# A change to a kernel

A Trainium2 kernel in Tile. Each change is traced through the code before it is run; then its result is given, and at the end why.

## The inputs

From the reference program:

~~~python
D_MODEL = 1024
BATCH = 1
SEQ = 2048
DEPTH = 1
CHUNK = 64
D_MIX = D_MODEL
N_GROUPS = 4
GROUP_W = D_MIX // N_GROUPS
HEAD_DIM = 64
FOX_HEADS = GROUP_W // HEAD_DIM
FOX_DH = HEAD_DIM
Q_BLOCK = 128
FOX_BIAS_INIT = 2.0
GDN_HEADS = GROUP_W // HEAD_DIM
GDN_DK = HEAD_DIM
GDN_DV = HEAD_DIM
GDN_CONV = 4
HG_HEADS = GROUP_W // HEAD_DIM
HG_DK = HEAD_DIM
HG_DV = HEAD_DIM
HG_KW = HG_HEADS * HG_DK
GLA_HEADS = GROUP_W // HEAD_DIM
GLA_DV = HEAD_DIM
GLA_DK = HEAD_DIM // 2
GLA_KW = GLA_HEADS * GLA_DK
GLA_RANK = 16
GLA_NORM = 16.0
LA_BLOCK = 16
D_FF = ((8 * D_MODEL // 3 + 255) // 256) * 256
FFN_CONV = 3
EPS = 1e-6
IN_SIZES = (
    3 * GROUP_W, FOX_HEADS,
    3 * GROUP_W, GDN_HEADS, GDN_HEADS, GROUP_W,
    HG_KW, HG_KW, GROUP_W, GROUP_W,
    2 * GLA_KW, GROUP_W, GLA_RANK, GROUP_W,
)
IN_COLS = sum(IN_SIZES)
kernel_name = 'hybrid_fox_gdn_hgrn2_gla_convffn'
_drawn_inputs = setup_inputs
def setup_inputs(seed: int = 0) -> dict:
    key = jax.random.key(seed)
    ks = jax.random.split(key, 24)
    f32 = jnp.float32
    def nrm(k, shape, scale):
        return scale * jax.random.normal(k, shape, f32)
    def gain(k, n):
        return 1.0 + 0.1 * jax.random.normal(k, (DEPTH, n), f32)
    dt = jnp.exp(jax.random.uniform(ks[8], (DEPTH, GDN_HEADS), f32, jnp.log(1e-3), jnp.log(1e-1)))
    return {
        'x': nrm(ks[0], (BATCH, SEQ, D_MODEL), 1.0),
        'norm1_g': gain(ks[1], D_MODEL),
        'w_in': nrm(ks[2], (DEPTH, D_MODEL, IN_COLS), D_MODEL ** -0.5),
        'fox_qn_g': gain(ks[3], FOX_DH),
        'fox_kn_g': gain(ks[4], FOX_DH),
        'fox_b_f': FOX_BIAS_INIT + nrm(ks[5], (DEPTH, FOX_HEADS), 0.1),
        'fox_on_g': gain(ks[6], FOX_DH),
        'gdn_conv_w': nrm(ks[7], (DEPTH, GDN_CONV, 3 * GROUP_W), GDN_CONV ** -0.5),
        'gdn_a_log': jnp.log(jax.random.uniform(ks[9], (DEPTH, GDN_HEADS), f32, 1.0, 16.0)),
        'gdn_dt_bias': dt + jnp.log(-jnp.expm1(-dt)),
        'gdn_on_g': gain(ks[10], GDN_DV),
        'hg_lb': nrm(ks[11], (DEPTH, HG_KW), 0.1),
        'hg_on_g': gain(ks[12], HG_DV),
        'gla_w_gk': nrm(ks[13], (DEPTH, GLA_RANK, GLA_KW), GLA_RANK ** -0.5),
        'gla_b_gk': nrm(ks[14], (DEPTH, GLA_KW), 0.1),
        'gla_on_g': gain(ks[15], GLA_DV),
        'w_out': nrm(ks[16], (DEPTH, D_MIX, D_MODEL), D_MIX ** -0.5),
        'norm2_g': gain(ks[17], D_MODEL),
        'w_up': nrm(ks[18], (DEPTH, D_MODEL, 2 * D_FF), D_MODEL ** -0.5),
        'ffn_conv_w': nrm(ks[19], (DEPTH, FFN_CONV, 2 * D_FF), FFN_CONV ** -0.5),
        'ffn_conv_b': nrm(ks[20], (DEPTH, 2 * D_FF), 0.02),
        'w_down': nrm(ks[21], (DEPTH, D_FF, D_MODEL), D_FF ** -0.5),
    }
def setup_inputs(seed=0):
    import zlib
    import numpy as np
    out = dict(_drawn_inputs(seed))
    spreads = {}
    factors = {'fox_b_f': 34.64, 'gla_b_gk': 4.799, 'ffn_conv_b': 4.508}
    for name, (base, spread) in spreads.items():
        noise = np.random.default_rng([zlib.crc32(name.encode()), seed]).standard_normal(out[name].shape)
        drawn = base * np.exp(spread * noise) if base else spread * noise
        out[name] = jnp.asarray(drawn.astype(out[name].dtype))
    for name, factor in factors.items():
        out[name] = (out[name] * factor).astype(out[name].dtype)
    return out
~~~

## The kernel

This version passes the check below. Parts that the changes do not touch are left out, as marked.

~~~python
from contextlib import ExitStack
from itertools import islice
import numpy as np
import concourse.bass as bass
import concourse.tile as tile
from concourse import mybir
from concourse._compat import with_exitstack
F32 = mybir.dt.float32
F32R = mybir.dt.float32r
U8 = mybir.dt.uint8
AF = mybir.ActivationFunctionType
ALU = mybir.AluOpType
AX = mybir.AxisListType
PSUM = bass.MemoryType.PSUM
DRAM = bass.MemoryType.DRAM
S = 2048
D = 1024
KT = D // 128
DFF = 2816
NF = DFF // 128
NB = 4
TB = 512
EPS = 1e-6
BIG = 2.0 ** 60
NEG = -1e30
AHEAD = 20000
N_DENSE, UP_CUT = 26, 16
AT_GDN, AT_HG, AT_GLA, PACE_FOX = (8, 0.8), (15, 1.1), (15, 1.35), 0.8e-3
V_STEPS, OUT_DELAY = 1, 3
PACE_FOX2, AT_OUT = 1.0, 0
FOX_A = 9
FM_SMALL, FM_FQ, FM_FK, FM_GQ, FM_GK, FM_GV, FM_GZ = 0, 1, 3, 5, 7, 9, 11
FM_HQ, FM_HF, FM_HG, FM_LQ, FM_LK, FM_LG = 13, 15, 17, 19, 20, 21
N_FM = 23
P_G, P_HF, P_HQ, P_LQ, P_LK, P_GATE, N_P = 0, 6, 8, 10, 11, 12, 18
TM_FV, TM_HI, TM_LV = 0, 1, 2
C_G1, C_G2, C_CONV, C_QN, C_KN, C_FON, C_GON, C_HON, C_LON = 0, 8, 16, 40, 41, 42, 43, 44, 45
C_LB, C_LBIAS, C_SBIAS, C_ALOG, C_SIGN = 46, 48, 49, 50, 51
N_COLS = 52
K_BLK2, K_STRICT, K_INCL, K_M16, K_M32, K_SCAN, K_DIAG = 0, 128, 192, 256, 320, 384, 896
N_CST = 1024
LV = (1, 2, 4, 8, 16)
def f32(ap):
    return ap.bitcast(F32)
class Stream:
    def __init__(self, runs, at, period, pace):
        self.runs, self.at, self.period, self.pace, self.start = runs, at, period, pace, at
    def step(self):
        size = next(self.runs[0], self)
        if size is not self:
            self.at += self.pace * (size or 1)
            return
        self.runs = self.runs[1:]
        self.start += self.period
        self.at = max(self.at, self.start)
def weave(streams, leads=None):
    while any(s.runs for s in leads or streams):
        min((s for s in streams if s.runs), key=lambda s: s.at).step()
class Kernel:
    def __init__(self, ctx, tc, ins, out, dbg=None):
        self.ctx, self.tc, self.nc, self.i, self.out = ctx, tc, tc.nc, ins, out
        self.dbg = dbg or {}
        self.h2, self.cols_tok, self.acc = [None] * NB, [None] * NB, [None] * NB
        self.fox_done, self.fox_early = 0, ExitStack()
    def pool(self, ctx, name, bufs, **k):
        return ctx.enter_context(self.tc.tile_pool(name=name, bufs=bufs, **k))
    def w4(self, *shape, dt=F32):
        return self.p4.tile([128, *shape], dt, name="w4")
    def w2(self, *shape, dt=F32):
        return self.p2.tile([128, *(shape or (TB,))], dt, name="w2")
    def wl(self, *shape):
        return self.pl.tile([128, *shape], F32, name="wl")
    def wx(self, *shape):
        return self.px.tile([128, *shape], F32, name="wx")
    def wt(self, *shape):
        return self.pt.tile([128, *(shape or (TB,))], F32, name="wt")
    def wg(self, *shape):
        return self.pg.tile([128, *(shape or (TB,))], F32, name="wg")
    def dump(self, name, ap):
        if name in self.dbg:
            self.nc.sync.dma_start(out=self.dbg[name], in_=ap)
    def mm3(self, ps, w_hi, w_lo, x_hi, x_lo, start, stop):
        mm = self.nc.tensor.matmul
        mm(ps, w_hi, x_hi, start=start, stop=False)
        mm(ps, w_hi, x_lo, start=False, stop=False)
        mm(ps, w_lo, x_hi, start=False, stop=stop)
    def rsqrt(self, out, in_, scale):
        act = self.nc.scalar.activation
        act(out=out, in_=in_, func=AF.Ln, scale=scale, bias=self.eps[:out.shape[0]])
        act(out=out, in_=out, func=AF.Exp, scale=-0.5)
    def silu(self, out, y, tmp, gain):
        nc = self.nc
        nc.scalar.activation(out=tmp, in_=y, func=AF.Exp, scale=-1.0)
        nc.vector.tensor_scalar(out=tmp, in0=tmp, scalar1=BIG, scalar2=1.0, op0=ALU.min, op1=ALU.add)
        nc.scalar.activation(out=tmp, in_=tmp, func=AF.Ln)
        nc.scalar.activation(out=tmp, in_=tmp, func=AF.Exp, scale=-1.0)
        nc.vector.scalar_tensor_tensor(out=out, in0=y, scalar=gain, in1=tmp, op0=ALU.mult, op1=ALU.mult)
    def log1p_exp_neg_abs(self, out, z, e, w):
        nc = self.nc
        nc.scalar.activation(out=e, in_=z, func=AF.Abs)
        nc.scalar.activation(out=e, in_=e, func=AF.Exp, scale=-1.0)
        nc.vector.tensor_scalar(out=w, in0=e, scalar1=1.0, scalar2=None, op0=ALU.add)
        nc.scalar.activation(out=out, in_=w, func=AF.Ln)
        nc.vector.scalar_tensor_tensor(out=w, in0=w, scalar=1.0, in1=e, op0=ALU.subtract, op1=ALU.subtract)
        nc.vector.tensor_tensor(out=out, in0=out, in1=w, op=ALU.subtract)
    def constants(self):
        nc, pool = self.nc, self.const
        self.eps = pool.tile([128, 1], F32, name="eps")
        nc.vector.memset(self.eps, EPS)
        self.ident = pool.tile([128, 128], F32, name="ident")
        nc.sync.dma_start(out=self.ident, in_=self.i["ident"])
        self.ones = pool.tile([128, 128], F32, name="ones")
        nc.vector.memset(self.ones, 1.0)
        self.cols = pool.tile([128, N_COLS], F32, name="cols")
        nc.sync.dma_start(out=self.cols, in_=self.i["cols"])
    def col(self, c, rows=slice(0, 128)):
        return self.cols[rows, c:c + 1]
    def head_norm(self, small, o, on, n, sq):
        nc = self.nc
        nc.scalar.activation(out=sq, in_=o, func=AF.Square)
        ss = small.tile([128, n * 4], F32, name="nss")
        nc.vector.tensor_reduce(out=ss, in_=sq.rearrange("p (g e) -> p g e", e=64), axis=AX.X, op=ALU.add)
        self.rsqrt(ss, ss, 1.0 / 64)
        nc.vector.tensor_tensor(
            out=on.rearrange("p (g e) -> p g e", e=64), in0=o.rearrange("p (g e) -> p g e", e=64),
            in1=ss[:, :, None].broadcast_to([128, n * 4, 64]), op=ALU.mult)
    def phase_mix(self):
# ... lines 128 to 130 left out
        with mixers as ctx:
# ... lines 132 to 143 left out
            cst = self.cst_p.tile([128, N_CST], F32, name="cst")
            nc.sync.dma_start(out=cst, in_=self.i["cst"])
            self.cst = cst
            self.lvmask = self.cst_p.tile([128, 5, 128], U8, name="lvmask")
# ... lines 148 to 150 left out
            self.wgk = self.cst_p.tile([16, 128], F32, name="wgk")
# ... lines 152 to 165 left out
    def k(self, c, n):
        return self.cst[:, c:c + n]
    def chunk_scan(self, out, x):
        for c in range(4):
            s = slice(c * 128, c * 128 + 128)
            self.nc.vector.tensor_tensor_scan(out=out[:, s], data0=self.ones, data1=x[:, s], initial=0.0,
                                              op0=ALU.mult, op1=ALU.add)
    def mix_state(self):
        nc, p = self.nc, self.cst_p
        self.nega = p.tile([128, 1], F32, name="nega")
        nc.scalar.activation(out=self.nega, in_=self.col(C_ALOG), func=AF.Exp)
        self.sbias = p.tile([128, 1], F32, name="sbias")
        nc.vector.tensor_tensor(out=self.sbias, in0=self.col(C_SBIAS), in1=self.col(C_SIGN), op=ALU.mult)
        lb = p.tile([128, 2], F32, name="lb")
        e = p.tile([128, 2], F32, name="lb_e")
        nc.vector.tensor_tensor(out=e, in0=self.cols[:, C_LB:C_LB + 2], in1=self.cols[:, C_LB:C_LB + 2], op=ALU.subtract)
        nc.scalar.activation(out=e, in_=e, func=AF.Exp)
        r = p.tile([128, 2], F32, name="lb_r")
# ... lines 184 to 186 left out
        self.lb_1m = p.tile([128, 2], F32, name="lb_1m")
        nc.vector.tensor_scalar(out=self.lb_1m, in0=lb, scalar1=-1.0, scalar2=1.0, op0=ALU.mult, op1=ALU.add)
        self.lb_l1m = p.tile([128, 2], F32, name="lb_l1m")
        nc.vector.tensor_scalar(out=self.lb_l1m, in0=self.lb_1m, scalar1=2.0 ** -63, scalar2=None, op0=ALU.max)
        nc.scalar.activation(out=self.lb_l1m, in_=self.lb_l1m, func=AF.Ln)
        self.lb_ln = p.tile([128, 2], F32, name="lb_ln")
        nc.vector.tensor_scalar(out=self.lb_ln, in0=lb, scalar1=2.0 ** -63, scalar2=None, op0=ALU.max)
        nc.scalar.activation(out=self.lb_ln, in_=self.lb_ln, func=AF.Ln)
        z = p.tile([128, 2], F32, name="lb_z")
        nc.vector.tensor_scalar(out=z, in0=lb, scalar1=0.0, scalar2=-1e38, op0=ALU.is_le, op1=ALU.mult)
        nc.vector.tensor_tensor(out=self.lb_ln, in0=self.lb_ln, in1=z, op=ALU.add)
        self.gS = p.tile([128, 2, 128], F32, name="gS")
        self.hS = p.tile([128, 2, 128], F32, name="hS")
        self.lS = p.tile([128, 1, 256], F32, name="lS")
        self.AT = [p.tile([128, 3 - nt, 4, 128], F32, name=f"AT{nt}") for nt in (1, 2)]
        for t in (self.gS, self.hS, self.lS, *self.AT):
            nc.gpsimd.memset(t, 0.0)
        self.carry = p.tile([128, 1], F32, name="carry")
        nc.vector.memset(self.carry, 0.0)
    def block_stats(self, b):
        nc = self.nc
        s2 = self.sm.tile([128, 4, 2], F32, name="xs2")
        for tt in range(4):
            rows = slice(b * TB + tt * 128, b * TB + (tt + 1) * 128)
            for n in range(2):
                with self.first():
                    xt = self.wp.tile([128, TB], F32, name="w_raw", bufs=2)
                    nc.sync.dma_start(out=xt, in_=self.i["x"][rows, n * TB:(n + 1) * TB])
                    nc.scalar.activation(out=xt, in_=xt, func=AF.Square, accum_out=s2[:, tt, n:n + 1])
                yield
        ss = self.sm.tile([128, 4], F32, name="xss")
        nc.vector.tensor_reduce(out=ss, in_=s2, axis=AX.X, op=ALU.add)
        self.rsqrt(ss, ss, 1.0 / D)
        ps = self.ps.tile([128, TB], F32, name="ps")
        for tt in range(4):
            nc.tensor.matmul(ps[:, tt * 128:(tt + 1) * 128], ss[:, tt:tt + 1].broadcast_to([128, 128]), self.ident,
                             start=True, stop=True)
        self.rr = self.hp.tile([128, TB], F32, name="rr")
        nc.scalar.copy(out=self.rr, in_=ps)
        yield
    def first_block(self):
        nc = self.nc
        ps = self.ps.tile([128, TB], F32, name="ps")
        xs = []
        for k in range(KT):
            if k % 2 == 0:
                x2 = self.wl(2, TB)
                nc.sync.dma_start(out=x2, in_=self.i["xT"][k:k + 2, :, 0:TB].rearrange("k p t -> p k t"))
            xs.append(x2[:, k % 2])
            sq = self.w2()
            nc.scalar.activation(out=sq, in_=xs[k], func=AF.Square)
            if k == 0:
                acc = sq
            else:
                nc.vector.tensor_tensor(out=acc, in0=acc, in1=sq, op=ALU.add)
        nc.tensor.matmul(ps, self.ones, acc, start=True, stop=True)
        self.rr = self.hp.tile([128, TB], F32, name="rr")
        self.rsqrt(self.rr, ps, 1.0 / D)
        return xs
    def block_h(self, b, xs=None):
        nc = self.nc
        rr = self.rr
        self.h_hi, self.h_lo = [], []
        for k in range(KT):
            if xs:
                xk = xs[k]
            else:
                xk = self.w2()
                nc.sync.dma_start(out=xk, in_=self.i["xT"][k, :, b * TB:(b + 1) * TB])
            nc.vector.tensor_tensor(out=xk, in0=xk, in1=rr, op=ALU.mult)
            hi = self.hp.tile([128, TB], F32R, name=f"h_hi{k}")
            lo = self.hp.tile([128, TB], F32R, name=f"h_lo{k}")
            g = self.col(C_G1 + k)
            nc.scalar.activation(out=hi, in_=xk, func=AF.Copy, scale=g)
            nc.vector.scalar_tensor_tensor(out=lo, in0=xk, scalar=g, in1=f32(hi), op0=ALU.mult, op1=ALU.subtract)
            self.h_hi.append(hi)
            self.h_lo.append(lo)
    def split(self, hi, lo, src):
        self.nc.scalar.copy(out=hi, in_=src)
        self.nc.vector.tensor_tensor(out=lo, in0=src, in1=f32(hi), op=ALU.subtract)
    def first(self):
        return self.tc.high_priority(offset=AHEAD)
    def load_half(self, src):
        with self.first():
            raw = self.wp.tile([128, TB], F32, name="w_raw", bufs=2)
            self.nc.sync.dma_start(out=raw, in_=src)
            hi = self.wp.tile([128, TB], F32R, name="w_hi")
            lo = self.wp.tile([128, TB], F32R, name="w_lo")
            self.split(hi, lo, raw)
        return hi, lo
    def load_w(self, src):
        parts = [self.load_half(src[:, n * TB:(n + 1) * TB]) for n in range(2)]
        return lambda k, w: tuple(t[:, k % 4 * 128:k % 4 * 128 + 128] for t in parts[k // 4])
    def proj_fm(self, t):
        w = self.load_w(self.i["w_fm"][t])
        ps = self.ps_mm.tile([128, TB], F32, name="ps_mm")
        for k in range(KT):
            self.mm3(ps, *w(k, 128), self.h_hi[k], self.h_lo[k], k == 0, k == KT - 1)
        return ps
    def proj_tm(self, t, consume):
        mm = self.nc.tensor.matmul
        ps = [self.ps_mm.tile([128, 2, 256], F32, name="ps_mm") for _ in range(2)]
        for kk in range(4):
            hi, lo = self.load_half(self.i["w_tm"][t, kk])
            for tt in range(4):
                o = ps[tt // 2][:, tt % 2]
                ts = slice(tt * 128, (tt + 1) * 128)
                for k in (2 * kk, 2 * kk + 1):
                    s = slice(k % 2 * 256, k % 2 * 256 + 256)
                    mm(o, self.h_hi[k][:, ts], hi[:, s], start=(k == 0 and tt % 2 == 0), stop=False,
                       skip_group_check=True)
                    mm(o, self.h_hi[k][:, ts], lo[:, s], start=False, stop=False, skip_group_check=True)
                    mm(o, self.h_lo[k][:, ts], hi[:, s], start=False, stop=(k == KT - 1), skip_group_check=True)
        for tt in range(4):
            consume(tt, ps[tt // 2][:, tt % 2])
    def in_proj(self, b):
        nc = self.nc
        bs = slice(b * TB, (b + 1) * TB)
        with self.first():
            self.block_h(b, self.first_block() if b == 0 else None)
            self.small_gates(b)
        stats = self.block_stats(b + 1) if b < NB - 1 else iter(())
        def put(t, slot, scale=None, gate=None):
            next(stats, None)
            ps = self.proj_fm(t)
            with self.first():
                o = self.w2()
                if gate is not None:
                    tmp = self.w2()
                    self.silu(o, ps, tmp, gate)
                elif scale is not None:
                    nc.scalar.activation(out=o, in_=ps, func=AF.Copy, scale=scale)
                else:
                    nc.scalar.copy(out=o, in_=ps)
                nc.sync.dma_start(out=self.p_scr[slot, :, bs], in_=o)
        def put_v(t, w):
            def consume(tt, ps):
                with self.first():
                    o = self.w2(256)
                    nc.scalar.copy(out=o, in_=ps)
                    nc.sync.dma_start(out=self.lv_scr[w, b, :, tt], in_=o)
            self.proj_tm(t, consume)
        yield
        for j in range(6):
            put(FM_GQ + j, P_G + j)
            yield
        for j in range(2):
            put(FM_HF + j, P_HF + j)
            yield
        for j in range(2):
            put(FM_HQ + j, P_HQ + j, gate=0.125)
            yield
        put_v(TM_HI, 0)
        yield
        put(FM_LQ, P_LQ, scale=32.0 ** -0.5)
        yield
        put(FM_LK, P_LK)
        yield
        put_v(TM_LV, 1)
        yield
        fox = self.group_fox(b)
        for n, (t, c) in enumerate(((FM_GZ, C_GON), (FM_HG, C_HON), (FM_LG, C_LON))):
            for j in range(2):
                if n + j:
                    next(fox)
                    yield
                put(t + j, P_GATE + 2 * n + j, gate=self.col(c))
                yield
        assert next(fox, self) is self
    def small_gates(self, b):
        nc = self.nc
        ps = self.proj_fm(FM_SMALL)
        z = self.wg()
        nc.scalar.activation(out=z, in_=ps, func=AF.Identity, scale=self.col(C_SIGN), bias=self.sbias)
        nc.sync.dma_start(out=self.gk_scr[b], in_=z[0:16, :])
        e = self.wg()
        w = self.wg()
        ls = self.wg()
        self.log1p_exp_neg_abs(ls, z, e, w)
        nc.vector.scalar_tensor_tensor(out=ls, in0=z, scalar=0.0, in1=ls, op0=ALU.min, op1=ALU.subtract)
        nc.vector.tensor_scalar(out=w, in0=ls, scalar1=self.nega, scalar2=None, op0=ALU.mult)
        G = z
        nc.vector.tensor_tensor_scan(out=G, data0=self.k(K_SCAN, TB), data1=w, initial=self.carry, op0=ALU.mult,
                                     op1=ALU.add)
        nc.vector.tensor_copy(out=self.carry, in_=G[:, TB - 1:TB])
        nc.sync.dma_start(out=self.c_scr[b], in_=G[32:36, :])
        nc.sync.dma_start(out=self.g_scr[b, 0], in_=G[96:100, :])
        nc.sync.dma_start(out=self.g_scr[b, 1], in_=ls[64:68, :])
        cols = self.cols_tok[b] = self.sm.tile([128, 2, 4, 4], F32, name="cols_tok")
        for w, (t, r) in enumerate(((G, 96), (ls, 64))):
            ps = self.ps.tile([128, TB], F32, name="ps")
            for tt in range(4):
                nc.tensor.transpose(ps[:, tt * 128:(tt + 1) * 128], t[:, tt * 128:(tt + 1) * 128], self.ident)
            cv = ps.rearrange("p (i r) -> p r i", r=128)[:, r:r + 4]
            if w == 0:
                nc.vector.tensor_copy(out=cols[:, w], in_=cv)
            else:
                nc.scalar.activation(out=cols[:, w], in_=cv, func=AF.Exp)
    def group_gdn(self, b):
        nc, gd = self.nc, self.gd
        bs = slice(b * TB, (b + 1) * TB)
        Gs, beta = self.cols_tok[b][:, 0], self.cols_tok[b][:, 1]
        ys = []
        for part in range(3):
            y = self.w4(2, TB)
            for t in range(2):
                j = part * 2 + t
                w = lambda i: self.col(C_CONV + j * 4 + i)
                raw = gd.tile([128, TB + 3], F32, name="g_raw", bufs=2)
                if b == 0:
                    nc.vector.memset(raw[:, 0:3], 0.0)
                    nc.sync.dma_start(out=raw[:, 3:], in_=self.p_scr[P_G + j, :, bs])
                else:
                    nc.sync.dma_start(out=raw, in_=self.p_scr[P_G + j, :, b * TB - 3:(b + 1) * TB])
                nc.scalar.activation(out=y[:, t], in_=raw[:, 0:TB], func=AF.Copy, scale=w(0))
                for i in range(1, 4):
                    nc.vector.scalar_tensor_tensor(out=y[:, t], in0=raw[:, i:i + TB], scalar=w(i), in1=y[:, t],
# ... lines 404 to 424 left out
        for part in range(2):
# ... lines 426 to 428 left out
            for t in range(2):
                ps = self.ps.tile([128, TB], F32, name="ps")
# ... lines 431 to 442 left out
        al = self.sm.tile([128, 2, 8], F32, name="g_al")
# ... lines 444 to 455 left out
        glast = self.sm.tile([128, 16], F32, name="glast")
# ... lines 457 to 468 left out
        for i in (0, 2):
            for hh in range(2):
                r = slice(hh * 64, hh * 64 + 64)
                ps = self.ps.tile([128, 2, 2, 128], F32, name="ps")
# ... lines 473 to 481 left out
        N, A = flat(Rb), Rg
        kout = self.w4(4, 256)
        vb = self.w4(4, 256)
        for i in range(4):
            ps = self.ps.tile([128, 2, 256], F32, name="ps")
# ... lines 487 to 495 left out
        D16 = gd.tile([128, 16, 16], F32, name="D16")
# ... lines 497 to 502 left out
        X16 = gd.tile([128, 16, 16], F32, name="X16")
        nc.gpsimd.memset(X16, 0.0)
        nc.gpsimd.memset(X16.rearrange("p a b -> p (a b)")[:, 0:256:17], 1.0)
        tmp = gd.tile([128, 256], F32, name="x16t")
# ... lines 507 to 514 left out
        Y16 = gd.tile([128, 16, 16], F32, name="Y16")
# ... lines 516 to 527 left out
        X, Y, Z = X16f, Y16f, self.w4(16, 64)
        def prod(lhs, rhs, g):
            ps = self.ps.tile([128, 8, 64], F32, name="ps")
            for half in range(2):
                r = slice(half * 64, half * 64 + 64)
                for n in range(8):
                    nc.tensor.matmul(ps[r, n, :], lhs[r, g * 8 + n, :], rhs[r, g * 8 + n, :], start=True, stop=True)
            return ps
# ... lines 536 to 543 left out
        Z = self.w4(16, 32)
        ps = self.ps.tile([128, 16, 32], F32, name="ps")
# ... lines 546 to 552 left out
        ps = self.ps.tile([128, 16, 32], F32, name="ps")
# ... lines 554 to 562 left out
        for c in range(8):
# ... lines 564 to 566 left out
            psA = self.ps.tile([128, TB], F32, name="ps")
# ... lines 568 to 570 left out
            R = self.ch.tile([128, 256], F32, name="g_R")
            nc.vector.tensor_tensor(out=R[p], in0=vb[p, i], in1=psA[p, 0:256], op=ALU.subtract)
            psV = self.ps.tile([128, TB], F32, name="ps")
# ... lines 574 to 576 left out
            vn = self.ch.tile([128, 256], F32, name="g_vn")
            nc.scalar.copy(out=vn[p], in_=psV[p, 0:256])
            psS = self.ps.tile([128, TB], F32, name="ps")
# ... lines 580 to 594 left out
    def lin_attn(self, b, nt, q, k, G, v, S_bd, o_tile):
# ... lines 596 to 602 left out
        for c in range(4):
            if c * 128 % span == 0:
                s0 = c * 128
                Gp, kp, qp = (t[:, :, s0:s0 + span] for t in (G, k, q))
                for h in (64, 32, 16, 8, 4, 2, 1):
                    X = self.wx(nt, span)
# ... lines 609 to 625 left out
                al = self.sm.tile([128, nt, n], F32, name="al")
# ... lines 627 to 630 left out
            def rows(h):
                return slice((h % per) * dk, (h % per) * dk + dk)
            def at(t, h, cc, lo, n):
                o0 = cc * 128 - s0 + lo
                return t[rows(h), h // per, o0:o0 + n]
            if nt == 2 or c % 2 == 0:
                ATg = self.AT[nt - 1]
                ATs = [ATg[:, u] for u in range(3 - nt)]
                for g in range(per):
                    p = self.ps2.tile([128, TB], F32, name="ps2")
# ... lines 641 to 652 left out
                    acc = self.ch.tile([128, 64], F32, name="l_acc")
# ... lines 654 to 658 left out
                    AT = ATs[0].rearrange("p (u g) t -> p u g t", g=2)[:, :, g] if nt == 2 else None
# ... lines 660 to 671 left out
            AT = ATs[c % len(ATs)]
            po = self.psl.tile([128, TB], F32, name="psl")
# ... lines 674 to 681 left out
            pt = self.psl.tile([128, TB], F32, name="psl")
            for t in range(nt):
                nc.tensor.transpose(pt[:, t * 128:t * 128 + 128], ko[:, t, cl:cl + 128], self.ident)
            kT = self.ch.tile([128, 256], F32, name="l_kT")
            nc.scalar.copy(out=kT[:, :nt * 128], in_=pt[:, :nt * 128])
            pu = self.psl.tile([128, TB], F32, name="psl")
# ... lines 688 to 697 left out
    def finish(self, b, o, base, sq, swapped):
# ... lines 699 to 702 left out
        for a in range(2):
            gate = new()
            nc.sync.dma_start(out=gate, in_=self.p_scr[P_GATE + base + a, :, b * TB:(b + 1) * TB])
            ps = (self.ps if swapped else self.psl).tile([128, TB], F32, name="ps" if swapped else "psl")
            for i in range(4):
# ... lines 708 to 710 left out
            if swapped:
                v3 = lambda t: t.rearrange("p (i f r) -> p i f r", f=2, r=64)
                for half in range(2):
                    nc.vector.tensor_tensor(out=v3(oT)[:, :, half], in0=v3(ps)[:, :, 1 - half],
                                            in1=v3(gate)[:, :, half], op=ALU.mult)
            else:
                nc.vector.tensor_tensor(out=oT, in0=ps, in1=gate, op=ALU.mult)
            nc.sync.dma_start(out=self.o_scr[base + a, :, b * TB:(b + 1) * TB], in_=oT)
    def group_hg(self, b):
        nc = self.nc
        bs = slice(b * TB, (b + 1) * TB)
        q, k, G = self.wl(2, TB), self.wl(2, TB), self.wl(2, TB)
        nc.sync.dma_start(out=q, in_=self.p_scr[P_HQ:P_HQ + 2, :, bs].rearrange("j p t -> p j t"))
        for j in range(2):
            z, e, w, l = (self.wt() for _ in range(4))
            nc.sync.dma_start(out=z, in_=self.p_scr[P_HF + j, :, bs])
            self.log1p_exp_neg_abs(l, z, e, w)
            nc.vector.scalar_tensor_tensor(out=e, in0=z, scalar=0.0, in1=l, op0=ALU.min, op1=ALU.subtract)
            nc.vector.scalar_tensor_tensor(out=w, in0=z, scalar=0.0, in1=l, op0=ALU.max, op1=ALU.add)
            nc.scalar.activation(out=w, in_=w, func=AF.Exp, scale=-1.0)
            nc.vector.tensor_scalar(out=k[:, j], in0=w, scalar1=self.lb_1m[:, j:j + 1], scalar2=None, op0=ALU.mult)
            l1m, ln = self.lb_l1m[:, j:j + 1], self.lb_ln[:, j:j + 1]
# ... lines 733 to 739 left out
            yield
        v = self.wl(4, 256)
        nc.sync.dma_start(out=v, in_=self.lv_scr[0, b])
        yield from self.lin_attn(b, 2, q, k, G, v, self.hS, G)
        self.finish(b, G, 2, self.wl(4 * 256), False)
    def group_gla(self, b):
        nc = self.nc
        bs = slice(b * TB, (b + 1) * TB)
        qk = self.wl(2, TB)
        nc.sync.dma_start(out=qk, in_=self.p_scr[P_LQ:P_LQ + 2, :, bs].rearrange("j p t -> p j t"))
        G = self.pt.tile([128, 1, TB], F32, name="gla_G", bufs=1)
        gk, z, e, w, l = (self.wt() for _ in range(5))
        nc.sync.dma_start(out=gk[0:16], in_=self.gk_scr[b])
        ps = self.psl.tile([128, TB], F32, name="psl")
        nc.tensor.matmul(ps, self.wgk, gk[0:16], start=True, stop=True)
        nc.scalar.activation(out=z, in_=ps, func=AF.Identity, bias=self.col(C_LBIAS))
        self.log1p_exp_neg_abs(l, z, e, w)
        nc.vector.scalar_tensor_tensor(out=e, in0=z, scalar=0.0, in1=l, op0=ALU.min, op1=ALU.subtract)
        nc.vector.tensor_scalar(out=e, in0=e, scalar1=1.0 / 16, scalar2=None, op0=ALU.mult)
        self.chunk_scan(G[:, 0], e)
        v = self.wl(4, 256)
        nc.sync.dma_start(out=v, in_=self.lv_scr[1, b])
        yield
        yield from self.lin_attn(b, 1, qk[:, 0:1], qk[:, 1:2], G, v, self.lS, qk)
        self.finish(b, qk, 4, self.wl(4 * 256), False)
    def group_fox(self, b):
        nc = self.nc
        bs = slice(b * TB, (b + 1) * TB)
        for j in range(4):
            ps = self.proj_fm(FM_FQ + j)
            t, f = self.w2(), self.w2()
            hi, lo = self.w2(dt=F32R), self.w2(dt=F32R)
            sq = f32(lo)
            with self.first():
                nc.scalar.copy(out=t, in_=ps)
                nc.scalar.activation(out=sq, in_=t, func=AF.Square)
            yield
            p2 = self.ps_mm.tile([128, TB], F32, name="ps_mm")
            nc.tensor.matmul(p2, self.k(K_BLK2, 128), sq, start=True, stop=True)
            with self.first():
                self.rsqrt(f, p2, 1.0 / 64)
                nc.vector.scalar_tensor_tensor(out=t, in0=t, scalar=0.125 if j < 2 else 1.0, in1=f, op0=ALU.mult,
                                               op1=ALU.mult)
                g = self.col(C_QN if j < 2 else C_KN)
                nc.scalar.activation(out=hi, in_=t, func=AF.Copy, scale=g)
                nc.vector.scalar_tensor_tensor(out=lo, in0=t, scalar=g, in1=f32(hi), op0=ALU.mult, op1=ALU.subtract)
                nc.sync.dma_start(out=self.qk_scr[0, j, :, bs], in_=f32(hi))
                nc.sync.dma_start(out=self.qk_scr[1, j, :, bs], in_=f32(lo))
        def v_out(tt, ps):
            with self.first():
                t = self.w2(4, 2, 64, dt=F32R)
                pv = ps.rearrange("p (h e) -> p h e", e=64)
                nc.scalar.copy(out=t[:, :, 0], in_=pv)
                nc.vector.tensor_tensor(out=t[:, :, 1], in0=pv, in1=f32(t[:, :, 0]), op=ALU.subtract)
                nc.sync.dma_start(out=self.v_scr[b * 4 + tt], in_=f32(t))
        self.proj_tm(TM_FV, v_out)
        yield
    def fox_pools(self):
        nc = self.nc
        right = lambda *a, **k: self.pool(self.ctx, *a, side="right", **k)
        self.fq = right("fq", 2)
        self.f1 = right("f1", 1)
        self.fsm = right("fsm", 2)
        self.fa = self.pool(self.fox_early, "fa", FOX_A, side="right")
        self.ps_s = self.ps_t = right("ps_s", 2, space=PSUM)
        self.ps_o = right("ps_o", 1, space=PSUM)
        self.ii = self.f1.tile([128, 64], F32, name="ii")
        nc.sync.dma_start(out=self.ii, in_=self.i["ii"])
        mk = self.f1.tile([128, 128], F32, name="mk")
        nc.sync.dma_start(out=mk, in_=self.i["maskneg"])
        self.mkr = self.f1.tile([128, 128], F32R, name="mkr")
        nc.vector.tensor_copy(out=self.mkr, in_=mk)
        self.idr = self.f1.tile([128, 128], F32R, name="idr")
        nc.vector.tensor_copy(out=self.idr, in_=self.ident)
        self.fox_stream = Stream([self.fox()], N_DENSE * NB, 0, PACE_FOX)
    def fox_tile(self, b, dt=F32):
        return self.fa.tile([128, 2 * TB], dt, name="fa") if b < 2 else self.big.tile([128, S], dt, name="big")
    def fox(self):
        late, values = [], iter(())
        def run_late():
            todo, late[:] = late[:], []
            for n, f in todo:
                late.append((n - 1, f)) if n > 1 else f()
        for b, a in ((b, a) for b in range(NB) for a in range(2)):
            sums = self.fsm.tile([128, 4, 2], F32, name="sums")
            for hh in range(2):
                head = self.fox_head(b, 2 * a + hh)
                for qp in range(2):
                    P = []
                    scores = self.fox_scores(b, qp, hh, head, P, sums)
                    for size in scores:
                        yield size
                        run_late()
                        for size in islice(values, V_STEPS):
                            yield size
                    yield from values
                    values = self.fox_values(b, a, hh, qp, head[3], P, sums, late)
        run_late()
        yield from values
        while late:
            run_late()
            yield 0
    def fox_head(self, b, h):
        nc = self.nc
        bs = slice(b * TB, (b + 1) * TB)
        N = (b + 1) * TB
        a = h // 2
        r = slice(h % 2 * 64, h % 2 * 64 + 64)
        with self.first():
            kst = self.fox_tile(b, F32R)
            qd = self.fq.tile([128, TB], F32R, name="qd")
            ql = self.fq.tile([64, TB], F32R, name="ql")
# ... lines 852 to 863 left out
    def fox_scores(self, b, qp, hh, head, P, sums):
        nc = self.nc
        mm = nc.tensor.matmul
        kst, (qd, ql), cr, _ = head
        for t in range(2):
# ... lines 869 to 871 left out
            mx = self.fsm.tile([128, 4], F32, name="mx")
            nkb = (n + TB - 1) // TB
            for kb in range(nkb):
                w = min(TB, n - kb * TB)
                ps = self.ps_s.tile([128, TB], F32, name="pt")
                kv = kst[:, kb * TB:kb * TB + w]
                last = kb == nkb - 1
                mm(ps[:, :w], qd[:, qs], kv, start=True, stop=False)
                mm(ps[:, :w], ql[:, qs], kv[0:64], start=False, stop=not last)
                if last:
                    mm(ps[:, w - 128:w], self.idr, self.mkr, start=False, stop=True)
                nc.vector.tensor_tensor_reduce(
                    out=s[:, kb * TB:kb * TB + w], in0=ps[:, :w], in1=cr[:, kb * TB:kb * TB + w],
                    scale=1.0, scalar=-3e38, op0=ALU.subtract, op1=ALU.max, accum_out=mx[:, kb:kb + 1])
                yield 2 * w
            neg = self.fsm.tile([128, 1], F32, name="neg")
# ... lines 888 to 891 left out
    def fox_values(self, b, a, hh, qp, vst, P, sums, late):
        nc = self.nc
        mm = nc.tensor.matmul
        if hh == 0 and qp == 0:
            self.fox_o = self.fq.tile([128, 4, 2, 64], F32, name="fo")
        o = self.fox_o
        po = self.ps_o.tile([128, TB], F32, name="po")
        nkt = b * 4 + 2 * qp + 2
        values = None
        for kp in range(nkt // 2):
            k0 = kp * 2
            full = kp < nkt // 2 - 1
            pt = self.ps_t.tile([128, TB], F32, name="pt")
# ... lines 905 to 908 left out
            hi = self.fq.tile([128, TB], F32R, name="p_hi")
            lo = self.fq.tile([128, TB], F32R, name="p_lo")
# ... lines 911 to 915 left out
            def values(k0=k0, full=full, hi=hi, lo=lo):
                for kk in range(2):
                    kt = k0 + kk
                    c0, cn = (0, 256) if kk == 0 or full else (128, 128)
                    for part in (hi, lo):
                        mm(po[:, c0:c0 + cn], vst[:, kt], part[:, kk * 256:kk * 256 + cn],
                           start=(kt == 0 and part is hi), stop=(kt == nkt - 1 and part is lo), skip_group_check=True)
        values()
        o2 = self.fq.tile([128, 256], F32, name="o2", bufs=1)
        nc.scalar.copy(out=o2, in_=po[:, 0:256])
        def back():
            for t in range(2):
                mm(po[:, 256 + t * 64:320 + t * 64], o2[:, t * 128:t * 128 + 128], self.ii, start=True, stop=True)
            nc.scalar.copy(out=o[:, 2 * qp:2 * qp + 2, hh], in_=po[:, 256:384].rearrange("p (t e) -> p t e", e=64))
        late.append((1, back))
        if hh and qp:
            late.append((1, lambda: self.fox_out(b, a, o, sums, late)))
        yield 2 * w
    def fox_out(self, b, a, o, sums, late):
        nc = self.nc
        sq = self.fq.tile([128, 8, 64], F32, name="fsq", bufs=1)
        og = o.rearrange("p t g e -> p (t g) e")
        nc.scalar.activation(out=sq, in_=og, func=AF.Square)
        ss = self.fsm.tile([128, 8], F32, name="fss")
        nc.vector.tensor_reduce(out=ss, in_=sq, axis=AX.X, op=ALU.add)
        rv = self.fsm.tile([128, 8], F32, name="frv")
        nc.vector.reciprocal(out=rv, in_=sums.rearrange("p t h -> p (t h)"))
        for _ in range(2):
# ... lines 944 to 947 left out
        def out():
            pt = self.ps_t.tile([128, TB], F32, name="pt")
            for t in range(4):
                nc.tensor.transpose(pt[:, t * 128:t * 128 + 128], o[:, t], self.ident)
            oT = self.fq.tile([128, 8, 64], F32, name="fsq", bufs=1).rearrange("p t e -> p (t e)")
            nc.scalar.activation(out=oT, in_=pt, func=AF.Copy, scale=self.col(C_FON))
            nc.sync.dma_start(out=self.o_scr[6 + a, :, b * TB:(b + 1) * TB], in_=oT)
            self.fox_done += 1
        late.append((OUT_DELAY, out))
    def phase_out(self):
        nc = self.nc
        with ExitStack() as ctx, ExitStack() as up:
# ... lines 960 to 964 left out
            self.ps_mm = left("ps_mmf", 3, space=PSUM)
            self.fox_stream.at, self.fox_stream.pace = 0, PACE_FOX2
            weave([self.fox_stream, Stream([self.dense(up)], AT_OUT, 0, 1)])
            up.close()
            self.dn = left("f_d", 3)
            self.phase_down()
    def up_pools(self, ctx):
        nc = self.nc
        self.fox_early.close()
        left = lambda *a: self.pool(ctx, *a)
        self.hp = left("f_h", 1)
        self.up = left("f_u", 2)
        self.yp = left("f_y", 1)
        self.fi = left("f_i", 2)
        self.fconv = self.yp.tile([128, 2 * NF, 4], F32, name="fconv")
        nc.sync.dma_start(out=self.fconv, in_=self.i["fconv"])
        self.halo = self.yp.tile([128, 2 * NF, 2], F32, name="halo")
        nc.gpsimd.memset(self.halo, 0.0)
    def dense(self, up):
        def ready(b):
            while self.fox_done < 2 * (b + 1):
                yield TB
        yield from ready(0)
        yield from self.out_proj(0)
        yield from ready(1)
        self.up_pools(up)
        out = self.out_proj(1)
        for _ in range(4):
            yield next(out)
        self.out_norm(0)
        self.ffn_in(0)
        yield from out
        yield from self.ffn_up(0, (0, 1), lambda: (self.out_norm(1), self.ffn_in(1)))
        for j in range(1, UP_CUT):
            yield from self.ffn_up(j, (0, 1))
        yield from ready(2)
        yield from self.out_proj(2)
        yield from ready(3)
        out = self.out_proj(3)
        for _ in range(4):
            yield next(out)
        self.out_norm(2)
        yield from out
        yield from self.ffn_up(UP_CUT, (0, 1), lambda: self.out_norm(3))
        for j in range(UP_CUT + 1, NF):
            yield from self.ffn_up(j, (0, 1))
        for b in (2, 3):
            self.ffn_in(b)
        for j in range(NF):
            yield from self.ffn_up(j, (2, 3))
    def out_tiles(self, b):
        if b == 1:
            hi, lo = ([self.hp.tile([128, TB], F32R, name=f"h2_{w}{k}_{b}") for k in range(KT)] for w in range(2))
            return hi, lo
        hi, lo = ([t[:, k] for t in (self.big.tile([128, 4, TB], F32R, name="big") for _ in range(2)) for k in range(4)]
                  for _ in range(2))
        return hi, lo
    def out_proj(self, b):
# ... lines 1023 to 1025 left out
        with self.first():
            o_hi, o_lo = self.out_tiles(b)
            for k in order:
                raw = self.fo.tile([128, TB], F32, name="fo")
                nc.sync.dma_start(out=raw, in_=self.o_scr[(k - 2) % KT, :, bs])
                self.split(o_hi[k], o_lo[k], raw)
        acc = self.acc[b] = self.fo.tile([128, TB], F32, name="fo_acc", bufs=2)
        for d in range(KT):
            w = self.load_w(self.i["w_out"][d])
            ps = self.ps_mm.tile([128, TB], F32, name="ps_mm")
            for n, k in enumerate(order):
                self.mm3(ps, *w(k, 128), o_hi[k], o_lo[k], n == 0, n == KT - 1)
                if n % 2 and n < KT - 1:
                    yield 6 * TB
            x2 = self.fo.tile([128, TB], F32, name="fo")
# ... lines 1041 to 1045 left out
            else:
                sq = self.fo.tile([128, TB], F32, name="fo_sq", bufs=1)
# ... lines 1048 to 1050 left out
    def out_norm(self, b):
        nc = self.nc
        r = self.acc[b]
        ps = self.ps_mm.tile([128, TB], F32, name="ps_mm")
        nc.tensor.matmul(ps, self.ones, r, start=True, stop=True)
        self.rsqrt(r, ps, 1.0 / D)
        nc.sync.dma_start(out=self.r2_scr[b], in_=r[0:1, :])
    def ffn_in(self, b):
        nc = self.nc
        h2 = self.h2[b] = []
        with self.first():
            r2 = self.fi.tile([128, TB], F32, name="r2", bufs=1)
            nc.sync.dma_start(out=r2, in_=self.r2_scr[b, 0].partition_broadcast(128))
            for k in range(KT):
                x2 = self.fi.tile([128, TB], F32, name="x2")
                nc.sync.dma_start(out=x2, in_=self.x2_scr[k, :, b * TB:(b + 1) * TB])
                nc.vector.tensor_tensor(out=x2, in0=x2, in1=r2, op=ALU.mult)
                g = self.col(C_G2 + k)
                hi = self.hp.tile([128, TB], F32R, name=f"h2_0{k}_{b % 2}")
                lo = self.hp.tile([128, TB], F32R, name=f"h2_1{k}_{b % 2}")
                nc.scalar.activation(out=hi, in_=x2, func=AF.Copy, scale=g)
                nc.vector.scalar_tensor_tensor(out=lo, in0=x2, scalar=g, in1=f32(hi), op0=ALU.mult, op1=ALU.subtract)
                h2.append((hi, lo))
    def ffn_up(self, j, blocks, between=None):
        nc = self.nc
        ws = [self.load_w(self.i["w_up"][g * NF + j]) for g in range(2)]
        for b in blocks:
            ys = []
            for g in range(2):
                c = g * NF + j
                ps = self.ps_mm.tile([128, TB], F32, name="ps_mm")
                for k in range(KT):
                    self.mm3(ps, *ws[g](k, 128), *self.h2[b][k], k == 0, k == KT - 1)
                    if k % 2 and (g == 0 or k < KT - 1):
                        yield 6 * TB
                u = self.up.tile([128, TB + 2], F32, name=f"u{g}")
# ... lines 1087 to 1091 left out
                y = self.yp.tile([128, TB], F32, name=f"y{g}")
# ... lines 1093 to 1105 left out
    def phase_down(self):
# ... lines 1107 to 1109 left out
        for half in range(2):
            W = []
            for b in range(NB):
                bs = slice(b * TB, (b + 1) * TB)
                ps = [p.tile([128, TB], F32, name=n) for p, n in banks[b % 2 * 4:b % 2 * 4 + 4]]
                for f in range(NF):
                    if b == 0:
                        if f % 4 == 0:
                            own = self.big if f // 4 < 4 else self.dn
                            W.append([own.tile([128, 4, TB], F32R, name="big", bufs=8 if f // 4 < 4 else 4)
                                      for _ in range(2)])
                        with self.first():
                            raw = self.fo.tile([128, TB], F32, name="fo")
# ... lines 1123 to 1129 left out
                for d in range(4):
                    x2 = self.dn.tile([128, TB], F32, name="x2o")
# ... lines 1132 to 1134 left out
    def run(self, phases=4):
        tc, ctx = self.tc, self.ctx
        dram = ctx.enter_context(tc.tile_pool(name="scr", bufs=1, space=DRAM))
        self.const = ctx.enter_context(tc.tile_pool(name="const", bufs=1))
        self.c_scr = dram.tile([NB, 4, TB], F32, name="c_scr")
        self.g_scr = dram.tile([NB, 2, 4, TB], F32, name="g_scr")
        self.d_scr = dram.tile([NB, 8, 16, 16, 16], F32, name="d_scr")
        self.i_scr = dram.tile([NB, 2, 8, 16, 16, 16], F32, name="i_scr")
        self.p_scr = dram.tile([N_P, 128, S], F32, name="p_scr")
        self.lv_scr = dram.tile([2, NB, 128, 4, 256], F32, name="lv_scr")
        self.gk_scr = dram.tile([NB, 16, TB], F32, name="gk_scr")
        self.o_scr = dram.tile([8, 128, S], F32, name="o_scr")
        self.qk_scr = dram.tile([2, 4, 128, S], F32, name="qk_scr")
        self.v_scr = dram.tile([16, 128, 4, 2, 64], F32, name="v_scr")
        self.x2_scr = dram.tile([8, 128, S], F32, name="x2_scr")
        self.r2_scr = dram.tile([NB, 1, TB], F32, name="r2_scr")
        self.a_scr = dram.tile([NF, 128, S], F32, name="a_scr")
# ... lines 1152 to 1160 left out
def kernel_body(ctx: ExitStack, tc: tile.TileContext, ins, out, dbg=None, phases=4):
    Kernel(ctx, tc, ins, out, dbg).run(phases)
# ... lines 1163 to 1180 left out
def _layout(i):
    g = lambda n: np.asarray(i[n])
    x = g("x")[0]
    w = g("w_in")[0]
    a = {"x": x, "xT": x.T.reshape(KT, 128, S)}
    small = np.zeros((D, 128), np.float32)
    small[:, 0:16] = w[:, 3340:3356]
# ... lines 1188 to 1200 left out
    for c, n in ((C_QN, "fox_qn_g"), (C_KN, "fox_kn_g"), (C_FON, "fox_on_g"), (C_GON, "gdn_on_g"),
                 (C_HON, "hg_on_g"), (C_LON, "gla_on_g")):
        cols[:, c] = np.tile(g(n)[0], 2)
# ... lines 1204 to 1219 left out
def kernel(**inputs):
    import concourse.bacc as bacc
    from concourse.bass_utils import run_bass_kernel_spmd
    arrays = _layout(inputs)
    nc = bacc.Bacc("TRN2", target_bir_lowering=False, num_devices=1)
    ins = {n: nc.dram_tensor(n, v.shape, mybir.dt.from_np(v.dtype), kind="ExternalInput").ap()
           for n, v in arrays.items()}
    out = nc.dram_tensor("yT", (KT, 128, S), F32, kind="ExternalOutput").ap()
    with tile.TileContext(nc) as tc:
        kernel_body(tc, ins, out)
    r = run_bass_kernel_spmd(nc, [arrays], core_ids=[0])
    return np.ascontiguousarray(r.results[0]["yT"].reshape(D, S).T)[None]
~~~

## The check

Each version is built for the chip and then run in the instruction-level simulator with its race detector on. The run must end, and the outputs must be finite and agree with the reference within bounds. A version can fail by a data race, a semaphore race, a deadlock, NaN or inf, wrong values, a read of memory that it has not written, or a refusal by the build. The simulator fills memory that was never written with NaN and refuses most reads of bytes that still belong to an earlier tile. Tile gives a tile its slot at its first write; tiles of one tag take their slots in the order in which the code first writes them, while other ready work may be reordered; a deadlock over slots is found when the kernel is built.

## Change 1, to the kernel above

~~~diff
--- before.py
+++ after.py
@@ -26,8 +26,8 @@
 AHEAD = 20000
 N_DENSE, UP_CUT = 26, 16
 AT_GDN, AT_HG, AT_GLA, PACE_FOX = (8, 0.8), (15, 1.1), (15, 1.35), 0.8e-3
-V_STEPS, OUT_DELAY = 1, 3
-PACE_FOX2, AT_OUT = 1.0, 0
+V_STEPS, OUT_DELAY = 1, 4
+PACE_FOX2, AT_OUT = 1.2, 0
 FOX_A = 9
 FM_SMALL, FM_FQ, FM_FK, FM_GQ, FM_GK, FM_GV, FM_GZ = 0, 1, 3, 5, 7, 9, 11
 FM_HQ, FM_HF, FM_HG, FM_LQ, FM_LK, FM_LG = 13, 15, 17, 19, 20, 21
@@ -282,6 +282,8 @@
         ps = self.ps_mm.tile([128, TB], F32, name="ps_mm")
         for k in range(KT):
             self.mm3(ps, *w(k, 128), self.h_hi[k], self.h_lo[k], k == 0, k == KT - 1)
+            if k % 2 and k < KT - 1:
+                yield 0.25
         return ps
     def proj_tm(self, t, consume):
         mm = self.nc.tensor.matmul
@@ -297,6 +299,8 @@
                        skip_group_check=True)
                     mm(o, self.h_hi[k][:, ts], lo[:, s], start=False, stop=False, skip_group_check=True)
                     mm(o, self.h_lo[k][:, ts], hi[:, s], start=False, stop=(k == KT - 1), skip_group_check=True)
+                if tt % 2 and kk + tt < 6:
+                    yield 0.125
         for tt in range(4):
             consume(tt, ps[tt // 2][:, tt % 2])
     def in_proj(self, b):
@@ -304,11 +308,12 @@
         bs = slice(b * TB, (b + 1) * TB)
         with self.first():
             self.block_h(b, self.first_block() if b == 0 else None)
-            self.small_gates(b)
+            for _ in self.small_gates(b):
+                pass
         stats = self.block_stats(b + 1) if b < NB - 1 else iter(())
         def put(t, slot, scale=None, gate=None):
             next(stats, None)
-            ps = self.proj_fm(t)
+            ps = yield from self.proj_fm(t)
             with self.first():
                 o = self.w2()
                 if gate is not None:
@@ -325,37 +330,39 @@
                     o = self.w2(256)
                     nc.scalar.copy(out=o, in_=ps)
                     nc.sync.dma_start(out=self.lv_scr[w, b, :, tt], in_=o)
-            self.proj_tm(t, consume)
+            yield from self.proj_tm(t, consume)
         yield
         for j in range(6):
-            put(FM_GQ + j, P_G + j)
-            yield
+            yield from put(FM_GQ + j, P_G + j)
+            yield 0.25
         for j in range(2):
-            put(FM_HF + j, P_HF + j)
-            yield
+            yield from put(FM_HF + j, P_HF + j)
+            yield 0.25
         for j in range(2):
-            put(FM_HQ + j, P_HQ + j, gate=0.125)
-            yield
-        put_v(TM_HI, 0)
-        yield
-        put(FM_LQ, P_LQ, scale=32.0 ** -0.5)
-        yield
-        put(FM_LK, P_LK)
-        yield
-        put_v(TM_LV, 1)
-        yield
+            yield from put(FM_HQ + j, P_HQ + j, gate=0.125)
+            yield 0.25
+        yield from put_v(TM_HI, 0)
+        yield 0.125
+        yield from put(FM_LQ, P_LQ, scale=32.0 ** -0.5)
+        yield 0.25
+        yield from put(FM_LK, P_LK)
+        yield 0.25
+        yield from put_v(TM_LV, 1)
+        yield 0.125
         fox = self.group_fox(b)
         for n, (t, c) in enumerate(((FM_GZ, C_GON), (FM_HG, C_HON), (FM_LG, C_LON))):
             for j in range(2):
                 if n + j:
-                    next(fox)
-                    yield
-                put(t + j, P_GATE + 2 * n + j, gate=self.col(c))
-                yield
+                    for size in fox:
+                        yield size or 0.25
+                        if not size:
+                            break
+                yield from put(t + j, P_GATE + 2 * n + j, gate=self.col(c))
+                yield 0.25
         assert next(fox, self) is self
     def small_gates(self, b):
         nc = self.nc
-        ps = self.proj_fm(FM_SMALL)
+        ps = yield from self.proj_fm(FM_SMALL)
         z = self.wg()
         nc.scalar.activation(out=z, in_=ps, func=AF.Identity, scale=self.col(C_SIGN), bias=self.sbias)
         nc.sync.dma_start(out=self.gk_scr[b], in_=z[0:16, :])
@@ -766,7 +773,7 @@
         nc = self.nc
         bs = slice(b * TB, (b + 1) * TB)
         for j in range(4):
-            ps = self.proj_fm(FM_FQ + j)
+            ps = yield from self.proj_fm(FM_FQ + j)
             t, f = self.w2(), self.w2()
             hi, lo = self.w2(dt=F32R), self.w2(dt=F32R)
             sq = f32(lo)
@@ -792,7 +799,7 @@
                 nc.scalar.copy(out=t[:, :, 0], in_=pv)
                 nc.vector.tensor_tensor(out=t[:, :, 1], in0=pv, in1=f32(t[:, :, 0]), op=ALU.subtract)
                 nc.sync.dma_start(out=self.v_scr[b * 4 + tt], in_=f32(t))
-        self.proj_tm(TM_FV, v_out)
+        yield from self.proj_tm(TM_FV, v_out)
         yield
     def fox_pools(self):
         nc = self.nc
~~~

### Trace

1. The diff, hunk by hunk.
 - Constants: `OUT_DELAY` goes from 3 to 4 and `PACE_FOX2` from 1.0 to 1.2. They affect when fox work is written out.
 - `proj_fm` becomes a generator. It yields 0.25 at k = 1, 3, 5 while one `ps_mm` bank accumulates.
 - `proj_tm` becomes a generator. It yields 0.125 inside the kk/tt loops while two `ps_mm` banks accumulate.
 - `in_proj`: `small_gates` is drained by a `for`, and `put` and `put_v` are delegated. Trailing yields become 0.25 or 0.125, and the fox step becomes a loop with a break.
 - `small_gates` and `group_fox` take `ps = yield from self.proj_fm(...)`. The `TM_FV` projection is delegated too.
 - No shape, tag, DRAM index or operand changes.

2. Are the generators all driven? `put` and `put_v` are called only through `yield from`. `small_gates` is consumed by `for _ in self.small_gates(b): pass`. `proj_fm` returns `ps` through `return ps`, and every printed caller takes it with `yield from`. No work is silently dropped.

3. Does a yield leave a priority block open? `small_gates` runs wholly within the first `with self.first()`, and its yields never leave `in_proj`. The bodies under `first()` in `put`, `v_out`, `consume`, `block_stats` and `group_fox` contain no yield. This closes.

4. Can another stream disturb an open accumulation? In the mixing phase the printed users of `ps_mm` are `proj_fm`, `proj_tm` and `p2`, all inside the one dense stream. Other groups write `ps`, `ps2`, `psl`, `ps_s` or `ps_o`, which are separate tiles, and two live tiles never share a bank. The flags stay `k == 0` and, in `proj_tm`, `k == 0 and tt % 2 == 0`. The Trainium skill's PSUM page says a first matmul clears bits for its whole bank and quadrants. The first matmul of each bank is still issued before its second half-bank group, so the idiom holds. The weight tags `w_raw`, `w_hi` and `w_lo` also have printed users only in this stream, so their order of first writes is unchanged.

5. Does the break kill the fox generator? `for size in fox: yield size or 0.25; if not size: break` leaves `fox` referenced, so it stays suspended. In `group_fox` the bare yields come four times in the j loop and once after `proj_tm`: five. The condition `if n + j` is true for five of six pairs. The final `assert next(fox, self) is self` therefore meets exhaustion. This closes.

6. Is the logical time of a block still 26? Before the change each step added 1 through `self.pace * (size or 1)`. There were 15 yields up to `put_v(TM_LV, 1)`, then 6 gate puts and 5 fox steps, for a total of 26 = `N_DENSE`.
 After the change:
 - The first bare `yield` gives 1.
 - A `put` gives 3 × 0.25 + 0.25 = 1.
 - `proj_tm` yields at (kk, tt) = (0,1), (0,3), (1,1), (1,3), (2,1), (2,3), (3,1), and (3,3) has sum 6. That is 7 × 0.125 = 0.875, and `yield 0.125` after `put_v` makes 1.
 - Each of the first four fox steps gives 3 × 0.25 + 0.25 = 1.
 - The fifth fox step gives 0.875 from `TM_FV`, and then the bare yield becomes 0.25 through `size or 0.25`. That is 1.125.
 The block total is 26.125.

7. Does the extra 0.125 vanish at a block end? `step` does `self.start += self.period` and `self.at = max(self.at, self.start)`. The stream construction lies in the left-out part of `phase_mix`. The names and `Stream([self.fox()], N_DENSE * NB, ...)` indicate start 0 and pace 1 for the dense stream. On that basis blocks begin at 0, 26.125, 52.25 and 78.375. The maximum keeps the lateness, so it accumulates.

8. When do the producers finish, compared with the consumers' starts? The offset of the finishing step from the block start is now later than before.
 - P_G slot 5: 6.75, against `AT_GDN` 8. At block 3 this is 85.125 against 86, which closes.
 - P_HQ: 10.75, HI: 11.875, LQ: 12.75, LK: 13.75, against 15. LK at block 3 is 92.125 against 93, which closes.
 - LV: the last step of `put_v(TM_LV, 1)` runs at 14.875, since only there does `consume` write `lv_scr[1, b]`. Block 0 is 14.875 against 15, in order. Block 1 is 41.0 against 41, a tie decided by list position. Block 2 is 67.125 against 67, and block 3 is 93.25 against 93. In the last two the consumer can come first.

9. What does GLA read on its first step? `group_gla` runs without a yield through `nc.sync.dma_start(out=v, in_=self.lv_scr[1, b])` and yields only after it. If its stream stands at 67, `min(..., key=lambda s: s.at)` selects it before the dense step at 67.125. All four tt stores of `lv_scr[1, 2]` come from that later dense step, because `consume` follows the whole kk loop. The load is then emitted ahead of its producer. Tile derives dependencies from the access history in trace order, so it records a write-after-read and holds the stores behind the load. The load reads bytes no instruction has written. There is no race to report, because the wrong order is enforced.

10. Can GLA be late enough to hide this? Its `at` would have to exceed 67.125 at block 2 and 93.25 at block 3, which needs a block to cost more than about 26 units at pace 1.35: at least 20 yields. The yields of `lin_attn` are left out. Its printed loops have four chunks, and for nt = 1 the group loop of four runs on two of them. One yield per group and per chunk gives 12, plus a few for the spans and the leading one, about 15 in all, or 20 units. That would leave GLA waiting exactly on its period. This remains an estimate.

11. The gates. P_GATE slots 4 and 5 finish by 25.875 within a block, at most 0.375 later in absolute time at block 3. `finish` reads them only after all of `lin_attn`, so about nine GLA yields are enough. GDN and HG gates are written earlier still. This place looks sound.

12. Fox pacing. `ready(b)` still waits on `fox_done`, which `out` increments after its store. `OUT_DELAY` = 4 only ages the entry by one more `run_late`, and `while late: run_late()` drains the tail. `o` has tag `fo` in `fq` with two buffers. A new `fo` comes once per (b, a), after four score/value rounds. At b = 0 a round has at least two score yields, so four delays expire before the slot is needed twice over. `PACE_FOX2` = 1.2 shifts interleaving only, since the dense stream gates itself on `fox_done`.

13. Weighing. The generator plumbing, PSUM groups and fox delay hold. The fault met first is the drift of 0.125 per block, which places GLA's load of `lv_scr[1, 2]` before its stores if the hidden stream settings and `lin_attn` length are as the printed constants suggest. The forecast is a read of DRAM never written. A GLA stream already behind its period would let the version pass.

Verdict before the run: it reads memory that it has not written, or goes out of bounds (chance of passing: 42 in 100).

### Result

The version produced NaN or inf.

~~~text
NonfiniteError: lv_scr_65 has 131072 nan elements, 100%
~~~

## Trying a fix

Steps 6 to 9 found this fault. The 131072 NaN elements are 128 × 4 × 256, one whole `[w, b]` block of `lv_scr`, likely `lv_scr[1, 1]`. The repair must take 0.125 off the fifth fox step; its closing bare `yield` is where the surplus enters.

~~~diff
--- before.py
+++ after.py
@@ -801,5 +801,5 @@
                 nc.sync.dma_start(out=self.v_scr[b * 4 + tt], in_=f32(t))
         yield from self.proj_tm(TM_FV, v_out)
-        yield
+        yield 0.125
     def fox_pools(self):
         nc = self.nc
~~~

The fifth fox step now costs 0.875 + 0.125 = 1, so a block is exactly 26 and the last LV step stays at 14.875, ahead of 15, in every block. The nonzero size skips the break, but `fox` then ends the loop by exhaustion and the final assert holds. The remaining risk is the later phase, where `OUT_DELAY` and `PACE_FOX2` reorder first writes of `big` tiles. That is unlikely to outweigh the restored order. Chance of passing: 84 in 100.

The patched version passed the check.

The pass confirms that the surplus 0.125 caused the NaN. The slice `lv_scr[1, 1]` and GLA's start of 41 stay likely, since they rest on left-out lines. The patch, not run on a chip, cures the fault: LV's stores are emitted first again, so Tile makes the load wait for them, and nothing of the change is given up. `OUT_DELAY` and `PACE_FOX2` passed with the rest, not alone.

## Why change 1 failed

The rule comes from the code. Across streams, `weave` emits the step with the smallest `at`, and on a tie the stream that stands first in the list. Tile orders a DRAM read after a write only if the write is emitted first. Before the change, whole units put the `TM_LV` stores at offset 14 in a block of exactly 26, against a likely GLA start of 15. A chip would be harmed too: the load is placed ahead of its producer and takes stale DRAM (not run).

The trace in hindsight. The forecast was right in mechanism, but it named a read of unwritten memory as the failure, while the check reported the NaN that such a read returned. Steps 6 to 9 decided it, and they hold.

Step 7 rested on left-out stream construction, and step 10 guessed the yields of `lin_attn` at "about 15 in all". The results fit both, since GLA did not lag enough to hide the drift. That settles the doubt in step 13 whether GLA was already behind. The patched version keeps `OUT_DELAY` at 4 and `PACE_FOX2` at 1.2 and passes, which agrees with step 12.

To carry over. When a scheduling step is split into fractional yields, add up every path, including a yield that a wrapper changes, carry any surplus into the later block starts, and compare each producer's last step with its consumer's start in every block, ties included. Where only emission order protects a DRAM scratch read, a drift of one eighth can put the read before its write.
